# A change to a kernel

A Trainium2 kernel in raw Bass. Each change is traced through the code before it is run; then its result is given, and at the end why.

## The inputs

From the reference program:

~~~python
D_MODEL = 1024
BATCH = 1
SEQ = 512
DEPTH = 2
HEAD_DIM = 64
N_HEADS = D_MODEL // HEAD_DIM
N_KV_HEADS = 4
GRID_W = 64
NA_ROWS_MAX = 8
NA_COLS = 16
WINDOW = 128
BLOCK = 128
N_BUCKETS = 32
MAX_EXACT = 8
MAX_DISTANCE = 128
D_FF = 4 * D_MODEL
N_MIXERS = 2
N_A_LAYERS = (DEPTH + 1) // 2
N_B_LAYERS = DEPTH // 2
EPS = 1e-6
kernel_name = "hybrid_natten_swa_sqrelu_encoder"
_drawn_inputs = setup_inputs
def setup_inputs(seed: int = 0) -> dict:
    key = jax.random.key(seed)
    ks = jax.random.split(key, 14)
    f32 = jnp.float32
    D = D_MODEL
    kvd = N_KV_HEADS * HEAD_DIM
    res_scale = (2 * DEPTH) ** -0.5
    return {
        "x": jax.random.normal(ks[0], (BATCH, SEQ, D), f32),
        "mix_norm": 1.0 + 0.01 * jax.random.normal(ks[1], (DEPTH, D), f32),
        "mlp_norm": 1.0 + 0.01 * jax.random.normal(ks[2], (DEPTH, D), f32),
        "final_norm": 1.0 + 0.01 * jax.random.normal(ks[3], (D,), f32),
        "na_w_qkv": jax.random.normal(ks[4], (N_A_LAYERS, D, 3 * D), f32) * D ** -0.5,
        "na_rpb": 0.1 * jax.random.normal(ks[5], (N_A_LAYERS, N_HEADS, 2 * NA_ROWS_MAX - 1, 2 * NA_COLS - 1), f32),
        "na_w_o": jax.random.normal(ks[6], (N_A_LAYERS, D, D), f32) * D ** -0.5 * res_scale,
        "swa_w_qkv": jax.random.normal(ks[7], (N_B_LAYERS, D, D + 2 * kvd), f32) * D ** -0.5,
        "swa_sinks": 0.5 * jax.random.normal(ks[8], (N_B_LAYERS, N_HEADS), f32),
        "swa_w_o": jax.random.normal(ks[9], (N_B_LAYERS, D, D), f32) * D ** -0.5 * res_scale,
        "t5_rel_table": 0.1 * jax.random.normal(ks[10], (N_BUCKETS, N_HEADS), f32),
        "mlp_w_in": jax.random.normal(ks[11], (DEPTH, D, D_FF), f32) * D ** -0.5,
        "mlp_w_out": jax.random.normal(ks[12], (DEPTH, D_FF, D), f32) * D_FF ** -0.5 * res_scale,
    }
def setup_inputs(seed=0):
    import zlib
    import numpy as np
    out = dict(_drawn_inputs(seed))
    spreads = {}
    factors = {'mix_norm': 8.0,
     'mlp_norm': 6.749,
     'final_norm': 36.432,
     'na_rpb': 7.66,
     'swa_sinks': 8.0,
     't5_rel_table': 33.43}
    for name, (base, spread) in spreads.items():
        noise = np.random.default_rng([zlib.crc32(name.encode()), seed]).standard_normal(out[name].shape)
        drawn = base * np.exp(spread * noise) if base else spread * noise
        out[name] = __import__('jax').numpy.asarray(drawn.astype(out[name].dtype))
    for name, factor in factors.items():
        out[name] = (out[name] * factor).astype(out[name].dtype)
    return out
~~~

## The kernel

This version passes the check below. Parts that the changes do not touch are left out, as marked.

~~~python
import numpy as np
from contextlib import ExitStack
import concourse.bass as bass
from concourse import mybir
F32 = mybir.dt.float32
F32R = mybir.dt.float32r
ALU = mybir.AluOpType
ACT = mybir.ActivationFunctionType
P = 128
D, SEQ, FF = 1024, 512, 4096
HD, HEADS, KV = 64, 16, 4
ROWS, COLS = 8, 64
NA_COLS = 16
KT = D // P
PAIRS = HEADS // 2
QT = SEQ // P
# ... lines 17 to 21 left out
QC = COLS // QT
# ... lines 23 to 30 left out
RELS = 2 * P + 1
T5_W = P - QC + BAND
UNIT = 6 * P
CH_NA, CH_NAO, CH_MLP0 = 0, 24, 32
CH_SW, CH_SWO, CH_MLP1 = 96, 108, 116
CHUNKS = 180
GR_NA, GR_NAO, GR_MLP0, GR_SW, GR_SWO, GR_MLP1 = 0, 24, 32, 80, 92, 100
# ... lines 38 to 43 left out
NA_EARLY = [(0, 8), (8, 14), (14, 20)]
SPLIT_AFTER = {0: 5, 2: 6, 5: 7, 6: 8, 7: 9}
UNITS_NA = 2 * PAIRS
TI_NA, TI_MLP0, TI_SW, TI_MLP1 = 0, 16, 48, 58
NORMS = 5
class At:
    def __init__(self, a, b=0, i=None):
        self.a, self.b, self.i = a, b, i
    def __add__(self, n):
        return At(self.a + n, self.b, self.i)
    def __mul__(self, n):
        return At(self.a * n, self.b * n, self.i)
    @property
    def v(self):
        return self.a if self.i is None or self.b == 0 else self.i * self.b + self.a
    @property
    def half(self):
        return At(self.a // 2, self.b // 2, self.i)
    @property
    def odd(self):
        return self.a % 2
def encoder(nc, xT, wstream, gains, rpb, sinks, rel_table, na_mask, onehot, out):
    t5_dram = nc.dram_tensor("t5_shifted", (QC, HEADS, T5_W), F32, kind="Internal").ap()
    rpb_dram = nc.dram_tensor("rpb_shifted", (QC, HEADS, RPB_R, BIASC), F32, kind="Internal").ap()
    with ExitStack() as ctx:
        def sb(name, shape, dt=F32):
            return ctx.enter_context(nc.sbuf_tensor(name, shape, dt))
        def sem(name):
            return ctx.enter_context(nc.semaphore(name))
        x = sb("x_res", [P, KT, SEQ])
        h_hi, h_lo = sb("h_hi", [P, KT, SEQ], F32R), sb("h_lo", [P, KT, SEQ], F32R)
        w_raw = sb("w_raw", [P, 2, CHUNK])
        w_hi, w_lo = sb("w_hi", [P, 2, CHUNK], F32R), sb("w_lo", [P, 2, CHUNK], F32R)
# ... lines 77 to 85 stand in the diff
        bias_m = sb("bias_masked", [P, 2, QT, WC, ROWS])
        rpb_pad = sb("rpb_pad", [HEADS, RPB_R, PITCH])
        onehot_sb = sb("onehot_sb", [32, RELS])
        sqsum = sb("sqsum", [P, SEQ])
        rstd = sb("rstd", [P, SEQ])
# ... lines 91 to 95 left out
        sink, nsink = sb("sink", [P, HEADS]), sb("nsink", [P, HEADS])
        table = sb("table", [32, HEADS])
        nmax, rsum = sb("nmax", [P, 2, QT]), sb("rsum", [P, 2, QT])
        esink, rden = sb("esink", [P, 2, QT]), sb("rden", [P, 2, 2, 2, 1])
        t5_row = vT[0:HEADS, :]
        sw_sink, sw_nsink = sb("sw_sink", [P, 2, 2]), sb("sw_nsink", [P, 2, 2])
# ... lines 102 to 109 stand in the diff
        rpb_landed, rpb_stored, t5_stored = sem("rpb_landed"), sem("rpb_stored"), sem("t5_stored")
        na_bias_landed = [sem("na_bias_landed0"), sem("na_bias_landed1")]
        t5_bias_landed = [sem("t5_bias_landed0"), sem("t5_bias_landed1")]
        y_stored, sinks_placed, rpb_stored_odd = sem("y_stored"), sem("sinks_placed"), sem("rpb_stored_odd")
        filled, pool_filled, ident_made = sem("filled"), sem("pool_filled"), sem("ident_made")
        t5_product, t5_cleared, t5_made = sem("t5_product"), sem("t5_cleared"), sem("t5_made")
        nsink_made = sem("nsink_made")
        w_hi_made, w_split, w_used = sem("w_hi_made"), sem("w_split"), sem("w_used")
        acc_taken = sem("acc_taken")
        early_done = sem("early_done")
        squared, tile_hi, tile_split = sem("squared"), sem("tile_hi"), sem("tile_split")
        x_prepared, h_split, sq_cleared = sem("x_prepared"), sem("h_split"), sem("sq_cleared")
        stat_done, std_made, rstd_made = sem("stat_done"), sem("std_made"), sem("rstd_made")
        bias_made, logits_begun = sem("bias_made"), sem("logits_begun")
        scores_done, logits_made, probs_made = sem("scores_done"), sem("logits_made"), sem("probs_made")
# ... lines 125 to 131 stand in the diff
        half_tokens = [slice(0, SEQ // 2), slice(SEQ // 2, SEQ)]
        last_stats = [misc_ps[:].rearrange("p a b -> p (a b)")[:, 0:SEQ // 2],
                      pt_ps[:, 0:2, :].rearrange("p a b -> p (a b)")]
        LAST_G = GR_MLP1 + 24 + HALF + KT - 1
        def f32(ap):
            return ap.bitcast(F32)
# ... lines 138 to 141 left out
        def in_tiles(t):
            return t.rearrange("p (j r c) -> p j r c", j=QT, c=QC)
        def by_tile(t):
            return t.rearrange("p (r j c) -> p j r c", j=QT, c=QC)
        def window(j):
            return slice(WIN0[j] * ROWS, (WIN0[j] + WC) * ROWS)
# ... lines 148 to 153 stand in the diff
            at = (n % 2) * UNIT + blocks * P * hh
            return probs[:, at:at + blocks * P]
        def half_tiles(t, g):
            return by_tile(t)[:, 2 * g:2 * g + 2, :, :]
        def half_blocks(t, hh):
            return t[:, 256 * hh:256 * (hh + 1)]
        def sw_unit_by(p, n, by):
            return p + (n + by) // 4, (n + by) % 4
        def sw_bank(g):
            return misc_ps if g else o_ps
# ... lines 164 to 167 left out
        def _(sp):
            def load_weights(c):
                if c.a >= 2 or c.b:
                    sp.wait_ge(w_split, (c + -1).v)
                sp.dma_start(w_raw[:, c.odd, :], wstream[c.v]).then_inc(w_landed[c.odd], 16)
# ... lines 173 to 183 left out
            for c in range(0, QC, 2):
                sp.dma_start(rpb_dram[c], rpb_pad[:, :, QC - 1 - c:QC - 1 - c + BIASC]).then_inc(rpb_stored, 16)
# ... lines 186 to 195 left out
        def _(pool):
            nc.gpsimd.memset(rpb_pad[:], 0.0).then_inc(pool_filled, 1)
            nc.gpsimd.memset(ident[:], 0.0).then_inc(pool_filled, 1)
            pool.wait_ge(pool_filled, 2)
# ... lines 200 to 208 stand in the diff
            def load_na_bias(pair):
                heads = bass.ds((pair * 2).v, 2)
                if pair.a >= 2 or pair.b:
                    pool.wait_ge(bias_made, (pair * 2 + -2).v)
                for r in range(ROWS):
                    pool.dma_start(bias[QC * r:QC * (r + 1), pair.odd, :, :],
                                   rpb_dram[:, heads, ROWS - 1 - r:RPB_R - r, :].rearrange("c h r u -> c h (r u)")
                                   ).then_inc(na_bias_landed[pair.odd], 16)
            def masked_bias(pair, g):
                if g == 0:
                    pool.wait_ge(na_bias_landed[pair.odd], ((pair.half + 1) * (16 * ROWS)).v)
                if pair.a >= 1 or pair.b:
                    pool.wait_ge(logits_made, (pair * 2 + (g - 1)).v)
                for i in range(4):
                    rows, j = bias[:, pair.odd, i // 2, :].rearrange("p (r u) -> p r u", u=BIASC), 2 * g + i % 2
                    ins = nc.gpsimd.tensor_tensor(bias_m[:, g, i, :, :].rearrange("p c r -> p r c"),
                                                  rows[:, :, U0[j]:U0[j] + WC],
                                                  mask[:, j:j + 1, :].to_broadcast([P, ROWS, WC]), ALU.add)
                ins.then_inc(bias_made, 1)
            def load_t5_bias(pair):
                heads = bass.ds((pair * 2).v, 2)
                for a in range(P // QC):
                    at = P - QC - QC * a
                    pool.dma_start(bias[QC * a:QC * (a + 1), pair.odd, :, :], t5_dram[:, heads, at:at + BAND]
                                   ).then_inc(t5_bias_landed[pair.odd], 16)
            def place_sinks(pair):
                heads = bass.ds((pair * 2).v, 2)
                nc.gpsimd.tensor_copy(sw_sink[:, pair.odd, :], sink[:, heads])
                nc.gpsimd.tensor_copy(sw_nsink[:, pair.odd, :], nsink[:, heads]).then_inc(sinks_placed, 1)
# ... lines 238 to 246 stand in the diff
                    pair = At(n, 2, i)
                    load_na_bias(pair + 1)
                    masked_bias(pair, 0)
                    masked_bias(pair, 1)
# ... lines 251 to 253 left out
            for q in range(QC):
                pool.dma_start(t5_dram[q], t5_row[:, QC - 1 - q:QC - 1 - q + T5_W]).then_inc(t5_stored, 16)
            pool.wait_ge(bias_made, HEADS)
            pool.wait_ge(t5_stored, 16 * QC)
# ... lines 258 to 261 left out
            with pool.Fori(1, PAIRS // 2) as i:
                for n in range(2):
                    pair = At(n, 2, i)
                    pool.wait_ge(probs_made, (pair * 4 + (UNITS_NA - 4)).v)
# ... lines 266 to 269 left out
        def _(pe):
# ... lines 271 to 278 left out
            def part(c, g, tile, ks, k0=0, first=True, last=True, taken=False):
# ... lines 280 to 283 left out
                for k in ks:
                    b = slice(k * P, (k + 1) * P)
                    ins = product(acc[g.odd][:], (w_hi[:, c.odd, b], w_lo[:, c.odd, b]), tile(k0 + k),
# ... lines 287 to 290 left out
            def early_part(ch, gr, heads_before, start, stop):
                heads = 0
                for n in range(start, stop):
# ... lines 294 to 303 left out
                    bank = acc[g][:] if g < 2 else s_ps[:, g - 2, :]
                    odd = (ch + c) % 2
                    ins = product(bank, (w_hi[:, odd, b], w_lo[:, odd, b]), u_tile(k), k == 0, k == KT - 1)
# ... lines 307 to 319 left out
            def transpose_v(blocks):
                for n, src in enumerate(blocks):
                    ins = nc.tensor.transpose(misc_ps[:, n, :], src, ident[:])
                ins.then_inc(vt_done, 1)
            def head_products(dst, queries, keys):
                parts = (((u_hi, k_hi), True, False), ((u_hi, k_lo), False, False), ((u_lo, k_hi), False, True))
                for (a, b), start, stop in parts:
                    for hh in range(2):
                        s = slice(HD * hh, HD * (hh + 1))
                        ins = nc.tensor.matmul(dst(hh), a[s, queries[0], queries[1]], b[s, keys[0], keys[1]],
                                               start=start, stop=stop)
                return ins
            def na_scores(p, g):
                unit = p * 2 + g
                if unit.a >= 1:
                    pe.wait_ge(logits_made, unit.v)
                for jj in range(2):
                    j = 2 * g + jj
                    ins = head_products(lambda hh: s_ps[:, hh, 256 * jj:256 * (jj + 1)],
                                        (8 + p.odd, slice(P * j, P * (j + 1))), (p.odd, window(j)))
                ins.then_inc(scores_done, 1)
            def na_transpose(p, g):
                unit = p * 2 + g
                pe.wait_ge(probs_made, (unit + 1).v)
                if unit.a >= 1:
                    pe.wait_ge(pt_split, unit.v)
                for j in range(QT):
                    for b in range(2):
                        ins = nc.tensor.transpose(pt_ps[:, 2 * j + b, :], na_probs[:, j, b * P:(b + 1) * P],
                                                  ident[:])
                ins.then_inc(pt_done, 1)
            def values(dst, tiles, v_blocks, hh):
# ... lines 352 to 358 stand in the diff
                                           start=b == 0, stop=b == last)
                    if not b:
                        low()
                return ins
            def transpose_o(done, bank):
                pe.wait_ge(o_summed, (done + 1).v)
# ... lines 365 to 385 stand in the diff
            def na_step(m, dense=True, attend=True, before=True):
                p, c, g = m + -1, m * 3 + CH_NA, m * 3 + GR_NA
                def dense_part(n, half=None):
                    if dense and m.a == 0 and n == 0:
                        part_after_norm(c, g, 0)
                    elif dense:
                        part(c + n, g + n, h_tile, ALL if half is None else ALL[4 * half:4 * half + 4])
                    else:
                        start, stop = NA_EARLY[n]
                        middle = (start + stop) // 2
                        early_part(CH_NAO, GR_NAO, 0, middle if half == 1 else start, middle if half == 0 else stop)
# ... lines 397 to 406 stand in the diff
                if attend:
                    na_transpose(p, 0)
                    na_v_blocks(p, 1)
                    na_scores(p, 1)
                dense_part(1)
# ... lines 412 to 426 stand in the diff
                    part(At(ch + EARLY + n), At(gr + EARLY + n), u_tile, ALL, taken=True)
                for n in range(2, 4):
                    part(At(ch + EARLY + n), At(gr + EARLY + n), u_tile, ALL)
            def last_group(split):
                pe.wait_ge(tile_split, split + HALF)
                for n, t in enumerate(half_tokens):
                    pe.wait_ge(acc_taken, LAST_G + n - 1)
                    bank = acc[1 - n][:, t]
                    for c in range(2):
                        if n == 0:
                            pe.wait_ge(w_split, CHUNKS - 1 + c)
                        for k in range(BLOCKS):
# ... lines 439 to 441 left out
                            ins = product(bank, (w_hi[:, c, b], w_lo[:, c, b]), (u_hi[:, kk, t], u_lo[:, kk, t]),
# ... lines 443 to 447 left out
                    ins.then_inc(w_used, 1)
# ... lines 449 to 488 left out
            def sw_transpose(p, n):
                unit = sw_unit(p, n)
# ... lines 491 to 493 left out
                for hh in range(2):
                    for b in range(SW_BLOCKS[n][1]):
                        ins = nc.tensor.transpose(pt_ps[:, at, :], sw_probs(n, hh)[:, b * P:(b + 1) * P], ident[:])
                        at += 1
                ins.then_inc(pt_done, 1)
            def sw_values(p, n):
# ... lines 500 to 503 left out
                for hh in range(2):
                    ins = values(sw_bank(n // 2)[:, 2 * hh + n % 2, :], range(nb * hh, nb * hh + nb),
# ... lines 506 to 512 left out
            def sw_step(m, before=True, last=None):
                p, c, g = m + -1, m + (CH_SW + 4), m + (GR_SW + 4)
                def dense_part(n):
                    if last == 8:
                        early_part(CH_SWO, GR_SWO, HEADS, n + 4, n + 5)
                    elif n < 4:
                        part(c, g, h_tile, [4 + n])
                    elif last == 7:
                        early_part(CH_SWO, GR_SWO, HEADS, n - 4, n - 3)
                    else:
                        part(c + 1, g + 1, h_tile, [n - 4])
# ... lines 524 to 538 left out
            na_step(At(0), attend=False)
            na_step(At(1), before=False)
            with pe.Fori(0, 3) as i:
                for n in range(2):
# ... lines 543 to 551 stand in the diff
            part(At(CH_SW + 2), At(GR_SW + 2), h_tile, ALL)
            sw_v_blocks(0)
            part(At(CH_SW + 3), At(GR_SW + 3), h_tile, ALL)
            part(At(CH_SW + 4), At(GR_SW + 4), h_tile, ALL)
            sw_v_blocks(1)
            part(At(CH_SW + 5), At(GR_SW + 5), h_tile, range(4))
            pe.wait_ge(v_split, UNITS_NA + 2)
# ... lines 559 to 572 left out
        def _(act):
            def split_weights(c):
                if c.a >= 2:
                    act.wait_ge(w_used, (c + -1).v)
                act.wait_ge(w_landed[c.odd], ((c.half + 1) * 16).v)
                nc.scalar.copy(w_hi[:, c.odd, :], w_raw[:, c.odd, :]).then_inc(w_hi_made, 1)
# ... lines 579 to 591 left out
            def load_sqrt():
                nc.scalar.activation(one[:, 0:1], ones[:, 0:1], ACT.Sqrt)
            def deviation(n):
                act.wait_ge(stat_done, n + 1)
                nc.scalar.activation(rstd[:], flat(misc_ps[:]), ACT.Sqrt, bias=eps[:], scale=1.0 / D
                                     ).then_inc(std_made, 1)
            def tile_high(g, e, dst, square=None, order=None):
                act.wait_ge(acc_taken, (g + 1).v)
                src = scaled[:, e.odd, :]
                if square is not None:
                    nc.scalar.activation(src, src, ACT.Square).then_inc(squared, 1)
                    act.wait_ge(squared, (square + 1).v)
                if order is not None:
                    dst, src = order[0](dst), order[1](src)
                nc.scalar.copy(dst, src).then_inc(tile_hi, 1)
            def v_high(batch, dst):
                act.wait_ge(vt_done, (batch + 1).v)
                nc.scalar.copy(dst, misc_ps[:].rearrange("p n (h d) -> p n h d", h=2)).then_inc(v_hi_made, 1)
            def exponent(src, slot, i):
                return nc.scalar.activation(src, src, ACT.Exp, bias=nmax[:, slot, i:i + 1], scale=-1.0,
                                            accum_out=rsum[:, slot, i:i + 1])
# ... lines 613 to 657 stand in the diff
            def output_projection(ch, gr, norm):
                split_weights(At(ch + EARLY))
                for k in range(KT):
                    prepare_x(norm, At(k), lambda: act.wait_ge(acc_taken, gr + k + 1))
                    if k in SPLIT_AFTER:
                        split_weights(At(ch + SPLIT_AFTER[k]))
                load_sqrt()
# ... lines 665 to 709 left out
            def sw_exp(p, n, hh):
# ... lines 711 to 713 left out
                else:
                    act.wait_ge(logits_made, (sw_unit(p, n) + 1).v)
                ins = exponent(sw_probs(n, hh), g, 2 * hh + n % 2)
                if hh == 1:
                    ins.then_inc(probs_made, 1)
            def sw_sinks(p, g):
                if g == 0:
                    act.wait_ge(sinks_placed, (p + 1).v)
                for hh in range(2):
                    s = slice(2 * hh, 2 * hh + 2)
                    ins = nc.scalar.activation(esink[:, g, s], nmax[:, g, s], ACT.Exp, bias=sw_sink[:, p.odd, hh:hh + 1])
                ins.then_inc(esink_made, 1)
# ... lines 726 to 732 stand in the diff
                    sw_exp(p, n, 0)
                    if n == 0 and before:
                        sw_o_high(p + -1, 0)
                    if n == 2 and before:
# ... lines 737 to 750 left out
            for k in range(KT):
                prepare_x(0, At(k), lambda: act.wait_ge(x_landed[k], 16))
                if k == 5:
                    split_weights(At(1))
            na_step(At(0), attend=False)
            na_step(At(1), before=False)
            with act.Fori(0, 3) as i:
# ... lines 758 to 763 stand in the diff
            deviation(2)
            split_weights(At(CH_SW + 2))
            tile_high(At(GR_SW), At(TI_SW), k_hi[:, 0, :])
            split_weights(At(CH_SW + 3))
# ... lines 768 to 786 left out
        def _(dve):
            def split_weights(c):
                dve.wait_ge(w_hi_made, (c + 1).v)
                nc.vector.tensor_tensor(w_lo[:, c.odd, :], w_raw[:, c.odd, :], f32(w_hi[:, c.odd, :]),
                                        ALU.subtract).then_inc(w_split, 1)
# ... lines 792 to 809 left out
            def scale(c, g, dst, factor, op=ALU.mult, order=lambda t: t):
# ... lines 811 to 817 left out
            def tile_low(e, dst, hi, order=(lambda t: t, lambda t: t)):
                dve.wait_ge(tile_hi, (e + 1).v)
                nc.vector.tensor_tensor(order[0](dst), order[1](scaled[:, e.odd, :]), order[0](f32(hi)),
                                        ALU.subtract).then_inc(tile_split, 1)
            def v_low(batch, s):
                dve.wait_ge(v_hi_made, (batch + 1).v)
                nc.vector.tensor_tensor(v_lo[:, s, :, :], misc_ps[:].rearrange("p n (h d) -> p n h d", h=2),
                                        f32(v_hi[:, s, :, :]), ALU.subtract).then_inc(v_split, 1)
            def pt_low(unit, blocks):
                dve.wait_ge(pt_hi_made, (unit + 1).v)
                nc.vector.tensor_tensor(pt_lo[:, 0:blocks, :], pt_ps[:, 0:blocks, :], f32(pt_hi[:, 0:blocks, :]),
                                        ALU.subtract).then_inc(pt_split, 1)
            def o_sum(done, unit, g, bank, dens):
                dve.wait_ge(pv_done, (unit + 1).v)
                parts = bank[:].rearrange("p i (t d) -> p i d t", t=2)
                dens(g)
                nc.vector.tensor_reduce(o_raw[:].rearrange("p h j d -> p (h j) d"), parts, mybir.AxisListType.X, ALU.add).then_inc(o_added, 1)
# ... lines 835 to 859 stand in the diff
            def na_logits(p, g):
                unit = p * 2 + g
                dve.wait_ge(scores_done, (unit + 1).v)
                dve.wait_ge(bias_made, (unit + 1).v)
                if unit.a >= 1:
                    dve.wait_ge(pt_done, unit.v)
                dve.sem_inc(logits_begun, 1)
# ... lines 867 to 894 stand in the diff
                    tile_low(e, k_lo[:, m.odd, :], k_hi[:, m.odd, :], (by_column, tokens))
                if attend:
                    if not dense:
                        split_weights(At(CH_NAO + 2))
# ... lines 899 to 904 left out
            def add_to_x(c, g, k):
                dve.wait_ge(w_used, (c + 1).v)
                nc.vector.tensor_tensor(x[:, k.v, :], acc[g.odd][:], x[:, k.v, :], ALU.add).then_inc(acc_taken, 1)
            def add_early(ch, done_before, k):
# ... lines 909 to 912 left out
                bank = acc[k][:] if k < 2 else s_ps[:, k - 2, :]
                nc.vector.tensor_tensor(x[:, k, :], bank, x[:, k, :], ALU.add).then_inc(acc_taken, 1)
            def output_projection(ch, gr, norm):
                def add(k):
                    if k < EARLY:
                        add_early(ch, 0 if norm == 1 else EARLY - 1, k)
                    else:
                        add_to_x(At(ch + k), At(gr + k), At(k))
                split_weights(At(ch + EARLY))
                add(0)
                for k in range(KT):
                    if k < EARLY - 1:
                        add(k + 1)
                    elif k >= EARLY:
                        add(k)
                    finish_x(norm, At(k))
                    if k in SPLIT_AFTER:
                        split_weights(At(ch + SPLIT_AFTER[k]))
            def last_norm():
                def add(n):
# ... lines 933 to 936 left out
                def reciprocal(n):
                    t = half_tokens[n]
                    dve.wait_ge(std_made, NORMS + n)
                    nc.vector.reciprocal(rstd[:, t], rstd[:, t]).then_inc(rstd_made, 1)
                    dve.wait_ge(rstd_made, NORMS + n)
# ... lines 942 to 988 left out
            def sw_logits(p, n):
                unit = sw_unit(p, n)
                dve.wait_ge(scores_done, (unit + 1).v)
                if n == 0:
                    dve.wait_ge(t5_bias_landed[p.odd], ((p.half + 1) * (16 * P // QC)).v)
                    dve.wait_ge(sinks_placed, (p + 1).v)
                dve.wait_ge(pt_done, (unit + -1).v)
# ... lines 996 to 998 left out
                for hh in range(2):
                    ins = logits(sw_probs(n, hh), s_ps[:, hh, 0:nb * P], bias[:, p.odd, hh, at:at + nb * P], sw_nsink[:, p.odd, hh:hh + 1],
                                 n // 2, 2 * hh + n % 2)
                    if hh == 0:
                        ins.then_inc(first_logits, 1)
                ins.then_inc(logits_made, 1)
            def sw_o_sum(p, g):
                done = p * 2 + (HEADS + g)
                def dens(g):
                    dve.wait_ge(esink_made, (p * 2 + (g + 1)).v)
                    nc.vector.tensor_tensor(dens_of(rden, g), rsum[:, g, :], esink[:, g, :], ALU.add).then_inc(den_made, 1)
                    made = p * 4 + (HEADS + 2 * g)
                    dve.wait_ge(den_made, (made + 1).v)
                    nc.vector.reciprocal(dens_of(rden, g), dens_of(rden, g)).then_inc(den_made, 1)
                    dve.wait_ge(den_made, (made + 2).v)
                o_sum(done, sw_unit(p, 2 * g + 1), g, sw_bank(g), dens)
# ... lines 1015 to 1021 stand in the diff
                tile_low(m + (TI_SW + 2), u_lo[:, 8 + m.odd, :], u_hi[:, 8 + m.odd, :])
            def sw_step(m, before=True, dense=True):
                p = m + -1
                for n in range(4):
                    sw_logits(p, n)
                    if n == 0 and before:
                        sw_o_low(p + -1, 0)
                    if n == 1 and before:
                        sw_o_sum(p + -1, 1)
                    if n == 2 and before:
# ... lines 1032 to 1041 stand in the diff
                        split_weights(m + (CH_SW + 5))
                    if n == 3 and not dense:
                        split_weights(m + (CH_SW + 6))
            nc.vector.memset(ones[:], 1.0).then_inc(filled, 1)
# ... lines 1046 to 1054 left out
            dve.wait_ge(consts_landed, 16 * 2)
            nc.vector.tensor_scalar(nsink[:], sink[:], -1.0, None, ALU.mult).then_inc(nsink_made, 1)
# ... lines 1057 to 1065 left out
            nc.vector.tensor_copy(t5_row[:, P - 1:P - 1 + RELS], flat(misc_ps[:])[0:HEADS, 0:RELS]).then_inc(t5_made, 1)
# ... lines 1067 to 1171 left out
~~~

## The check

Each version is built for the chip and then run in the instruction-level simulator with its race detector on. The run must end, and the outputs must be finite and agree with the reference within bounds. A version can fail by a data race, a semaphore race, a deadlock, NaN or inf, wrong values, a read of memory that it has not written, or a refusal by the build. The simulator fills memory that was never written with NaN and refuses most reads of bytes that still belong to an earlier tile.

## Change 1, to the kernel above

~~~diff
--- before.py
+++ after.py
@@ -77,9 +77,11 @@
         u_hi, u_lo = sb("u_hi", [P, HALF, SEQ], F32R), sb("u_lo", [P, HALF, SEQ], F32R)
         k_hi, k_lo = sb("k_hi", [P, 2, SEQ], F32R), sb("k_lo", [P, 2, SEQ], F32R)
         v_parts = sb("v_parts", [P, 8, 2, 2, HD], F32R)
-        v_hi, v_lo = v_parts[:, :, :, 0, :], v_parts[:, :, :, 1, :]
+        v_quarters = v_parts[:].rearrange("p n h t d -> p n (h t) d")
+        v_hi, v_lo = v_quarters[:, :, 0:4:3, :], v_quarters[:, :, 1:3, :]
         o_raw, o_tok = sb("o_raw", [P, 2, 2, HD]), sb("o_tok", [P, 2, 2, HD])
-        pt_hi, pt_lo = sb("pt_hi", [P, 8, P], F32R), sb("pt_lo", [P, 8, P], F32R)
+        pt_parts = sb("pt_parts", [P, 2, 8, P], F32R)
+        pt_hi, pt_lo = pt_parts[:, 0, :, :], pt_parts[:, 1, :, :]
         bias = sb("bias_pairs", [P, 2, 2, BAND])
         probs = sb("probs", [P, 2 * UNIT])
         vT = sb("vT", [P, SEQ])
@@ -102,8 +104,8 @@
         acc = [ctx.enter_context(nc.psum_tensor(f"acc{n}", [P, SEQ], F32)) for n in range(2)]
         s_ps = ctx.enter_context(nc.psum_tensor("s_ps", [P, 2, 512], F32))
         pt_ps = ctx.enter_context(nc.psum_tensor("pt_ps", [P, 8, P], F32))
-        o_ps = ctx.enter_context(nc.psum_tensor("o_ps", [P, QT, P], F32))
-        misc_ps = ctx.enter_context(nc.psum_tensor("misc_ps", [P, QT, P], F32))
+        om_ps = ctx.enter_context(nc.psum_tensor("om_ps", [P, 2, QT, P], F32))
+        o_ps, misc_ps = om_ps[:, 0, :, :], om_ps[:, 1, :, :]
         w_landed = [sem("w_landed0"), sem("w_landed1")]
         x_landed = [sem(f"x_landed{k}") for k in range(KT)]
         gain_landed, consts_landed, table_landed = sem("gain_landed"), sem("consts_landed"), sem("table_landed")
@@ -125,7 +127,8 @@
         pt_done, pt_hi_made, pt_split, pv_done = sem("pt_done"), sem("pt_hi_made"), sem("pt_split"), sem("pv_done")
         o_added, o_summed, ot_done, esink_made = sem("o_added"), sem("o_summed"), sem("ot_done"), sem("esink_made")
         vt_done, v_hi_made, v_split = sem("vt_done"), sem("v_hi_made"), sem("v_split")
-        den_made = sem("den_made")
+        den_made, exp_made, na_first_logits = sem("den_made"), sem("exp_made"), sem("na_first_logits")
+        o_shifted = sem("o_shifted")
         first_logits = sem("first_logits")
         o_hi_made, o_split = sem("o_hi_made"), sem("o_split")
         y_made = sem("y_made")
@@ -148,6 +151,9 @@
         def flat(t):
             return t.rearrange("p a b -> p (a b)")
         last_square = probs[:, SEQ:2 * SEQ]
+        o_far = o_raw[:].rearrange("p h j d -> p (h j d)").rearrange("p (j n) -> p j n", j=2)
+        o_t = o_tok[:].rearrange("p h j d -> p (h j d)").rearrange("p (j n) -> p j n", j=2)
+        TOP, BOTTOM = slice(0, HD), slice(HD, P)
         na_probs = probs[:, 0:QT * ROWS * WC].rearrange("p (j n) -> p j n", j=QT)
         def sw_probs(n, hh):
             blocks = SW_BLOCKS[n][1]
@@ -200,9 +206,6 @@
             nc.gpsimd.affine_select(out=ident[:], in_=ident[:], compare_op=ALU.not_equal, fill=1.0, base=0,
                                     pattern=[[-1, P]], channel_multiplier=1).then_inc(ident_made, 1)
             pool.dma_start(mask[:], na_mask).then_inc(consts_landed, 16)
-            pool.dma_start(sink[:], sinks.partition_broadcast(P)).then_inc(consts_landed, 16)
-            pool.dma_start(table[:], rel_table).then_inc(table_landed, 16)
-            pool.dma_start(onehot_sb[:], onehot).then_inc(table_landed, 16)
             pool.wait_ge(rpb_landed, 16)
             for c in range(1, QC, 2):
                 pool.dma_start(rpb_dram[c], rpb_pad[:, :, QC - 1 - c:QC - 1 - c + BIASC]).then_inc(rpb_stored_odd, 16)
@@ -238,9 +241,12 @@
             pool.wait_ge(rpb_stored, 16 * QC // 2)
             pool.wait_ge(rpb_stored_odd, 16 * QC // 2)
             load_na_bias(At(0))
+            load_na_bias(At(1))
+            pool.dma_start(sink[:], sinks.partition_broadcast(P)).then_inc(consts_landed, 16)
+            pool.dma_start(table[:], rel_table).then_inc(table_landed, 16)
+            pool.dma_start(onehot_sb[:], onehot).then_inc(table_landed, 16)
             pool.wait_ge(consts_landed, 16 * 2)
             masked_bias(At(0), 0)
-            load_na_bias(At(1))
             masked_bias(At(0), 1)
             with pool.Fori(0, PAIRS // 2 - 1) as i:
                 for n in range(1, 3):
@@ -352,7 +358,8 @@
                 last = len(tiles) - 1
                 for b, (t, n) in enumerate(zip(tiles, v_blocks)):
                     def low():
-                        nc.tensor.matmul(dst[:, 0:HD], pt_lo[:, t, :], v_hi[:, n, hh, :], start=False, stop=False)
+                        nc.tensor.matmul(dst[:, HD * hh:HD * (hh + 1)], pt_lo[:, t, :], v_hi[:, n, hh, :], start=False,
+                                         stop=False)
                     if b:
                         low()
                     ins = nc.tensor.matmul(dst, pt_hi[:, t, :], v_parts[:, n, hh, :, :].rearrange("p a b -> p (a b)"),
@@ -365,21 +372,27 @@
                 for jj in range(2):
                     ins = nc.tensor.transpose(bank[:, jj, :], o_tok[:, jj, :, :].rearrange("p a b -> p (a b)"), ident[:])
                 ins.then_inc(ot_done, 1)
+            def outputs_read(units):
+                pe.wait_ge(o_summed, units.v)
             def na_values(p, g):
                 unit = p * 2 + g
                 pe.wait_ge(pt_split, (unit + 1).v)
-                pe.wait_ge(v_split, (unit + 1).v)
+                pe.wait_ge(v_split, (p * 2 + 2).v)
                 if unit.a >= 1:
-                    pe.wait_ge(o_split, unit.v)
-                for i in range(4):
-                    hh, j = i // 2, 2 * g + i % 2
-                    ins = values(o_ps[:, i, :], [2 * i, 2 * i + 1], [2 * j, 2 * j + 1], hh)
+                    outputs_read(unit)
+                for jj in range(2):
+                    for hh in range(2):
+                        for b in range(2):
+                            ins = nc.tensor.matmul(om_ps[:, jj, 2 * hh:2 * hh + 2, :],
+                                                   v_parts[:, 2 * (2 * g + jj) + b, hh, :, :].rearrange("p a b -> p (a b)"),
+                                                   pt_parts[:, :, 2 * (2 * hh + jj) + b, :], start=b == 0, stop=b == 1)
                 ins.then_inc(pv_done, 1)
             def na_v_blocks(p, batch):
                 if batch == 0:
                     pe.wait_ge(acc_taken, (p * 3 + (GR_NA + 3)).v)
                     if p.a >= 1:
                         pe.wait_ge(v_split, (p * 2).v)
+                        outputs_read(p * 2)
                 else:
                     pe.wait_ge(v_split, (p * 2 + 1).v)
                 transpose_v([vT[:, window(2 * batch + j)][:, P * b:P * (b + 1)] for j in range(2) for b in range(2)])
@@ -397,10 +410,8 @@
                 if attend:
                     pe.wait_ge(tile_split, (p * 2 + (TI_NA + 2)).v)
                     na_scores(p, 0)
+                    dense_part(0, 0)
                     na_v_blocks(p, 0)
-                if attend and before:
-                    dense_part(0, 0)
-                    transpose_o(p * 2 + -1, o_ps)
                     dense_part(0, 1)
                 else:
                     dense_part(0)
@@ -412,15 +423,13 @@
                 if attend:
                     na_values(p, 0)
                     na_transpose(p, 1)
-                    dense_part(2, 0)
-                    transpose_o(p * 2, o_ps)
-                    dense_part(2, 1)
+                dense_part(2)
+                if attend:
                     na_values(p, 1)
-                else:
-                    dense_part(2)
             def output_projection(ch, gr, heads_before, start, bank):
                 early_part(ch, gr, heads_before, start, LAST_OUT)
-                transpose_o(At(heads_before + HEADS - 1), bank)
+                if bank is not None:
+                    transpose_o(At(heads_before + HEADS - 1), bank)
                 early_part(ch, gr, heads_before, LAST_OUT, len(EARLY_BLOCKS))
                 for n in range(2):
                     pe.wait_ge(acc_taken, gr + n + 1)
@@ -543,9 +552,10 @@
                     na_step(At(2 + n, 2, i))
             na_step(At(8), dense=False)
             pe.wait_ge(table_landed, 16 * 2)
+            outputs_read(At(UNITS_NA))
             nc.tensor.matmul(flat(misc_ps[:])[0:HEADS, 0:RELS], table[:], onehot_sb[:], start=True,
                              stop=True).then_inc(t5_product, 1)
-            output_projection(CH_NAO, GR_NAO, 0, NA_EARLY[-1][1], o_ps)
+            output_projection(CH_NAO, GR_NAO, 0, NA_EARLY[-1][1], None)
             mlp(CH_MLP0, GR_MLP0, TI_MLP0, 1)
             part_after_norm(At(CH_SW), At(GR_SW), 2)
             part(At(CH_SW + 1), At(GR_SW + 1), h_tile, ALL)
@@ -613,45 +623,62 @@
             def pt_high(unit, blocks):
                 act.wait_ge(pt_done, (unit + 1).v)
                 nc.scalar.copy(pt_hi[:, 0:blocks, :], pt_ps[:, 0:blocks, :]).then_inc(pt_hi_made, 1)
-            def o_high(done, tile, g, grid, bank):
-                act.wait_ge(ot_done, (done + 1).v)
-                dst, src = u_hi[:, tile.v, :], bank[:, 0:2, :]
-                if grid:
-                    dst, src = half_tiles(dst, g), src.rearrange("p j (r c) -> p j r c", c=QC)
-                else:
-                    dst, src = half_blocks(dst, g), flat(src)
-                nc.scalar.copy(dst, src).then_inc(o_hi_made, 1)
+            def na_o_shift(p, g):
+                unit = p * 2 + g
+                act.wait_ge(pv_done, (unit + 1).v)
+                if unit.a >= 1:
+                    act.wait_ge(o_summed, unit.v)
+                nc.scalar.copy(o_far[TOP, :, :], om_ps[BOTTOM, :, 0, :])
+                nc.scalar.copy(o_far[BOTTOM, :, :], om_ps[TOP, :, 2, :]).then_inc(o_shifted, 1)
             def na_o_high(p, g):
-                o_high(p * 2 + g, p, g, True, o_ps)
+                unit = p * 2 + g
+                act.wait_ge(o_summed, (unit + 1).v)
+                nc.scalar.copy(half_tiles(u_hi[:, p.v, :], g),
+                               o_t.rearrange("p j (r c) -> p j r c", c=QC)).then_inc(o_hi_made, 1)
             def na_exp(p, g):
                 unit = p * 2 + g
-                act.wait_ge(logits_made, (unit + 1).v)
+                act.wait_ge(na_first_logits, (unit + 1).v)
                 for i in range(4):
+                    if i == 2:
+                        act.wait_ge(logits_made, (unit + 1).v)
                     ins = exponent(na_probs[:, i, :], g, i)
+                ins.then_inc(exp_made, 1)
+            def na_normalise(p, g):
+                unit = p * 2 + g
+                act.wait_ge(den_made, (unit + 1).v)
+                for i in range(4):
+                    ins = nc.scalar.activation(na_probs[:, i, :], na_probs[:, i, :], ACT.Copy,
+                                               scale=rden[:, g, i // 2, i % 2, :])
                 ins.then_inc(probs_made, 1)
             def na_step(m, dense=True, attend=True, before=True):
                 p, c, g = m + -1, m * 3 + CH_NA, m * 3 + GR_NA
                 if attend:
-                    v_high(p * 2, v_hi[:, 0:4, :, :])
+                    if before:
+                        na_o_shift(p + -1, 1)
                     na_exp(p, 0)
                     if before:
                         na_o_high(p + -1, 1)
+                    na_normalise(p, 0)
+                    v_high(p * 2, v_hi[:, 0:4, :, :])
+                if dense and m.a == 0:
+                    load_sqrt()
+                    deviation(0)
+                if attend:
+                    pt_high(p * 2, 8)
+                    v_high(p * 2 + 1, v_hi[:, 4:8, :, :])
                 if dense:
-                    if m.a == 0:
-                        load_sqrt()
-                        deviation(0)
                     split_weights(c + 2)
                     tile_high(g, m * 2 + TI_NA, u_hi[:, 8 + m.odd, :], order=(in_tiles, by_tile))
                 if attend:
-                    pt_high(p * 2, 8)
-                    v_high(p * 2 + 1, v_hi[:, 4:8, :, :])
                     na_exp(p, 1)
+                    na_normalise(p, 1)
                 if dense:
                     split_weights(c + 3)
                     tile_high(g + 1, m * 2 + (TI_NA + 1), k_hi[:, m.odd, :], order=(by_column, tokens))
                 if attend:
                     if not dense:
                         split_weights(At(CH_NAO + 2))
+                    na_o_shift(p, 0)
                     pt_high(p * 2 + 1, 8)
                     na_o_high(p, 0)
                 split_weights(c + 4 if dense else At(CH_NAO + 3))
@@ -726,7 +753,8 @@
             def sw_pt_high(p, n):
                 pt_high(sw_unit(p, n), 2 * SW_BLOCKS[n][1])
             def sw_o_high(p, g):
-                o_high(p * 2 + (HEADS + g), p, g, False, sw_bank(g))
+                act.wait_ge(ot_done, (p * 2 + (g + 1)).v)
+                nc.scalar.copy(half_blocks(u_hi[:, p.v, :], g), flat(sw_bank(g)[:, 0:2, :])).then_inc(o_hi_made, 1)
             def sw_step(m, before=True, dense=True):
                 p = m + -1
                 for n in range(4):
@@ -758,6 +786,7 @@
                 for n in range(2):
                     na_step(At(2 + n, 2, i))
             na_step(At(8), dense=False)
+            na_o_shift(At(7), 1)
             na_o_high(At(7), 1)
             output_projection(CH_NAO, GR_NAO, 1)
             mlp(CH_MLP0, GR_MLP0, TI_MLP0, 0, 1)
@@ -835,25 +864,30 @@
                 dve.wait_ge(o_added, (done + 1).v)
                 nc.vector.tensor_tensor(o_tok[:].rearrange("p j h d -> p h j d"), o_raw[:],
                                         rden[:, g, :, :, :].to_broadcast([P, 2, 2, HD]), ALU.mult).then_inc(o_summed, 1)
-            def o_low(done, tile, g, grid, bank):
-                dve.wait_ge(o_hi_made, (done + 1).v)
-                hi, lo, src = f32(u_hi[:, tile.v, :]), u_lo[:, tile.v, :], bank[:, 0:2, :]
-                if grid:
-                    hi, lo = half_tiles(hi, g), half_tiles(lo, g)
-                    src = src.rearrange("p j (r c) -> p j r c", c=QC)
-                else:
-                    hi, lo, src = half_blocks(hi, g), half_blocks(lo, g), flat(src)
-                nc.vector.tensor_tensor(lo, src, hi, ALU.subtract).then_inc(o_split, 1)
             def dens_of(t, g):
                 return t[:, g, :, :, :].rearrange("p a b c -> p (a b c)")
+            def na_inverse(p, g):
+                unit = p * 2 + g
+                dve.wait_ge(exp_made, (unit + 1).v)
+                nc.vector.reciprocal(dens_of(rden, g), rsum[:, g, :]).then_inc(den_made, 1)
             def na_o_sum(p, g):
                 unit = p * 2 + g
-                def dens(g):
-                    nc.vector.reciprocal(dens_of(rden, g), rsum[:, g, :]).then_inc(den_made, 1)
-                    dve.wait_ge(den_made, (unit + 1).v)
-                o_sum(unit, unit, g, o_ps, dens)
+                dve.wait_ge(pv_done, (unit + 1).v)
+                dve.wait_ge(o_shifted, (unit + 1).v)
+                if unit.a >= 1:
+                    dve.wait_ge(o_split, unit.v)
+                nc.vector.tensor_tensor(o_t[TOP, :, :], om_ps[TOP, :, 0, :], o_far[TOP, :, :], ALU.add)
+                nc.vector.tensor_tensor(o_t[BOTTOM, :, :], om_ps[BOTTOM, :, 3, :], o_far[BOTTOM, :, :],
+                                        ALU.add).then_inc(o_added, 1)
+                dve.wait_ge(o_added, (unit + 1).v)
+                nc.vector.tensor_tensor(o_t[TOP, :, :], om_ps[TOP, :, 1, :], o_t[TOP, :, :], ALU.add)
+                nc.vector.tensor_tensor(o_t[BOTTOM, :, :], om_ps[BOTTOM, :, 2, :], o_t[BOTTOM, :, :],
+                                        ALU.add).then_inc(o_summed, 1)
             def na_o_low(p, g):
-                o_low(p * 2 + g, p, g, True, o_ps)
+                unit = p * 2 + g
+                dve.wait_ge(o_hi_made, (unit + 1).v)
+                nc.vector.tensor_tensor(half_tiles(u_lo[:, p.v, :], g), o_t.rearrange("p j (r c) -> p j r c", c=QC),
+                                        half_tiles(f32(u_hi[:, p.v, :]), g), ALU.subtract).then_inc(o_split, 1)
             def logits(dst, scores, add, start, slot, i):
                 return nc.vector.tensor_tensor_reduce(out=dst, in0=scores, in1=add, scale=-1.0, scalar=start,
                                                       op0=ALU.add, op1=ALU.min, accum_out=nmax[:, slot, i:i + 1])
@@ -867,28 +901,34 @@
                 for i in range(4):
                     ins = logits(na_probs[:, i, :], s_ps[:, i // 2, 256 * (i % 2):256 * (i % 2 + 1)],
                                  bias_m[:, g, i, :, :].rearrange("p c r -> p (c r)"), -LOWEST, g, i)
+                    if i == 1:
+                        ins.then_inc(na_first_logits, 1)
                 ins.then_inc(logits_made, 1)
             def na_step(m, dense=True, attend=True, before=True):
                 p, c, g = m + -1, m * 3 + CH_NA, m * 3 + GR_NA
                 if attend:
+                    na_logits(p, 0)
                     if before:
                         na_o_sum(p + -1, 1)
-                    na_logits(p, 0)
-                    v_low(p * 2, slice(0, 4))
+                    na_inverse(p, 0)
                     if before:
                         na_o_low(p + -1, 1)
+                    v_low(p * 2, slice(0, 4))
                 if dense:
                     if m.a == 0:
                         reciprocal_deviation(0)
                     e = m * 2 + TI_NA
                     scale_tile(c, g, e, HD ** -0.5)
-                    split_weights(c + 2)
-                    tile_low(e, u_lo[:, 8 + m.odd, :], u_hi[:, 8 + m.odd, :], (in_tiles, by_tile))
                 if attend:
+                    na_logits(p, 1)
                     pt_low(p * 2, 8)
                     v_low(p * 2 + 1, slice(4, 8))
-                    na_logits(p, 1)
                 if dense:
+                    split_weights(c + 2)
+                if attend:
+                    na_inverse(p, 1)
+                if dense:
+                    tile_low(e, u_lo[:, 8 + m.odd, :], u_hi[:, 8 + m.odd, :], (in_tiles, by_tile))
                     e = m * 2 + (TI_NA + 1)
                     scale_tile(c + 1, g + 1, e, 1.0)
                     split_weights(c + 3)
@@ -1015,7 +1055,9 @@
             def sw_pt_low(p, n):
                 pt_low(sw_unit(p, n), 2 * SW_BLOCKS[n][1])
             def sw_o_low(p, g):
-                o_low(p * 2 + (HEADS + g), p, g, False, sw_bank(g))
+                dve.wait_ge(o_hi_made, (p * 2 + (HEADS + g + 1)).v)
+                nc.vector.tensor_tensor(half_blocks(u_lo[:, p.v, :], g), flat(sw_bank(g)[:, 0:2, :]),
+                                        half_blocks(f32(u_hi[:, p.v, :]), g), ALU.subtract).then_inc(o_split, 1)
             def scale_queries(m):
                 scale_tile(m + (CH_SW + 4), m + (GR_SW + 4), m + (TI_SW + 2), HD ** -0.5)
             def queries_low(m):
@@ -1032,10 +1074,10 @@
                         sw_o_low(p + -1, 1)
                     if n == 2 and dense:
                         scale_queries(m)
+                    if n == 3 and dense:
+                        queries_low(m)
                     if n == 3:
                         sw_o_sum(p, 0)
-                    if n == 3 and dense:
-                        queries_low(m)
                     if before or n >= 1:
                         sw_pt_low(*sw_unit_by(p, n, -1))
                     if n == 0:
~~~

### Trace

1. The hunks in order, facts only.
- Buffers: `v_hi`/`v_lo` become quarters 0,3 and 1,2 of `v_parts`; `pt_hi`/`pt_lo` become halves of `pt_parts`.
- PSUM: `o_ps`, `misc_ps` become the two halves of `om_ps`.
- New semaphores `exp_made`, `na_first_logits`, `o_shifted`; new views `o_far` (on `o_raw`), `o_t` (on `o_tok`), `TOP`, `BOTTOM`.
- Pool: the sink, table and onehot DMAs move behind `load_na_bias(At(0))` and `load_na_bias(At(1))`.
- PE: `values` puts the low product in column half `hh`; `na_values` uses V as the stationary operand; new `outputs_read`; NA `transpose_o` calls go; `na_step` is reordered; a wait precedes the T5 matmul.
- ACT: `na_o_shift`, a new `na_o_high`, `na_exp` split over two waits, `na_normalise`, `na_step` reordered, one shift after pair 7, `sw_o_high` inlined with a smaller `ot_done` count.
- DVE: `na_inverse`, a four-add `na_o_sum`, new `na_o_low`, early increment in `na_logits`, `na_step` reordered, `sw_o_low` inlined, `queries_low` ahead of `sw_o_sum(p, 0)`.

2. Layout of V. With `(h t)` merged, `0:4:3` gives quarters 0 and 3, and `1:3` gives 1 and 2. Head 0 holds [hi, lo], head 1 [lo, hi]. Both views have shape [P, 8, 2, 64], as `v_high` and `v_low` need. In SW, `pt_lo` × `v_hi` goes to columns `HD*hh`, the hi half, and `o_sum` reduces over `t`. The sum is unchanged.

3. Arithmetic of `na_values`. The stationary operand is [128 keys, 128 (t d)], the moving one `pt_parts[:, :, tile, :]` is [128, 2, 128], so the output is [128, 2, 128]: 256 columns in bank `jj`. Tile `2*(2*hh+jj)+b` matches `na_transpose`, which stores probability row i = 2hh+jj at 2i+b. V block `2*(2g+jj)+b` matches window 2g+jj.
Head 0 needs top(0) + bottom(0) + top(1); head 1 needs bottom(2) + top(2) + bottom(3). `na_o_shift` brings bottom(0) to TOP and top(2) to BOTTOM. `na_o_sum` adds om 0 and 1 on TOP, 3 and 2 on BOTTOM. All terms are present once; lo×lo is dropped.

4. Accumulation flags. One group in bank jj (hh=0) ends before the next one's `start=b == 0` clears the bank's bits. The Trainium skill's PSUM page says that only bits are cleared, and that a group open in the same bank would be harmed. None is open. Each jj half is 4×128×4 = 2048 bytes, one bank; acc 2 + s 2 + pt 2 + om 2 = 8 banks.

5. Does `na_values` overwrite V transposes in `misc_ps`? Bank 1 now carries outputs too. `pe.wait_ge(v_split, (p * 2 + 2).v)` makes both batches' reads complete first. For p=0: v_split ≥ 2. In the other direction, `na_v_blocks(p, 0)` has `outputs_read(p * 2)`: p=1 needs o_summed ≥ 2, p=7 needs 14. `na_values(p, 1)` needs o_summed ≥ 2p+1. T5 writes `misc_ps` after o_summed ≥ 16. Each closes.

6. ACT against DVE on `om_ps`. DVE waits `o_shifted` ≥ unit+1, so the shift's two reads precede its adds. ACT's next shift waits o_summed ≥ unit, so `o_far` is free as well. `o_t` is rewritten after o_split ≥ unit, which follows `o_low`, which follows `o_hi_made`. The second adds read `o_t` after `o_added` ≥ unit+1; the increment sits on the later of the two first adds, in a FIFO engine. ACT moves 64 partitions from 64 to 0 and from 0 to 64, on quadrant starts. Each DVE add takes one PSUM and one SBUF operand on the same start. The operands are legal.

7. Softmax. `na_first_logits` fires after i=1. ACT then handles rows 0,1 while DVE writes rows 2,3: disjoint columns of `na_probs` and `nmax`. At i=2 ACT waits `logits_made`. `na_normalise` reads the exponentials after `den_made` ≥ unit+1, which comes through `exp_made`, so the ACT read-after-write is ordered. `rden[:, g, i // 2, i % 2, :]` is element i of the flattened four, [P, 1]. Reuse of `rsum` and `rden` on the next pair is behind those two waits. `den_made` still counts one per NA unit, so SW's `p * 4 + (HEADS + 2 * g)` holds.

8. Reuse of `pt_parts` and `v_parts`. `pt_high(2p+1)` waits for a transpose issued after `na_values(p, 0)`; the next pair's waits for one after `na_values(p, 1)`. PE matmuls complete in program order by the skill's TensorE page. `v_high(2p+2)` likewise follows `na_v_blocks(p+1, 0)`.

9. Deadlock over a middle step, m=4, p=3.
- PE: scores 6; half of dense 0; V batch 6 (o_summed ≥ 6); rest of dense 0; transpose 6; V batch 7; scores 7; dense 1; values 6; transpose 7; dense 2; values 7.
- DVE: logits 6, o_sum 5, inverse 6, o_low 5, v_low 6, scale, logits 7, pt_low 6, v_low 7, split, inverse 7, tile_low.
- ACT: shift 5, exp 6, o_high 5, normalise 6, v_high 6, pt_high 6, v_high 7, split, tile_high, exp 7, normalise 7, split, tile_high, shift 6, pt_high 7, o_high 6.
o_sum 5 needs pv_done 6 (values 5, previous step) and shift 5, first on ACT. Scores 7 need only v_split 7 from v_low 6. Exp 7 precedes nothing that inverse 7 needs except tile_high, fed by the earlier scale. Values 7 need o_summed 7 from shift 6, which needs values 6. No cycle appears. The DVE tail (lines 899 to 904) is left out; its calls `pt_low` and `na_o_sum(p, 0)` depend on the two PE instructions that both precede dense 2.

10. First and last trips. m=0 has no attend; `deviation(0)` still precedes its split. m=1 has p=0, unit.a=0, so the o_summed and o_split waits are skipped. At m=8 the half early part now precedes V batch 14; an o_split of 14 would come from o_low 13, which does not need that batch. ACT's added `na_o_shift(At(7), 1)` gives `o_shifted` 16.

11. Is T5 a cycle? PE waits o_summed ≥ 16 before `t5_product`; DVE's `na_o_sum(At(7), 1)` must come before its own wait for that product. Lines 1057 to 1065 are left out, so the order is not shown. Nothing printed puts it behind the T5 copy.

12. Moved DMAs. Pool waits there only for the rpb semaphores; `load_na_bias(At(1))` has a<2 and no wait. The sink lands before `masked_bias` passes `consts_landed` ≥ 32, and `nsink` waits for the same count. Table and onehot are read after `table_landed` ≥ 32.

13. SW counts. NA no longer increments `ot_done`, and `sw_o_high` waits p*2+g+1, counting SW only. `o_hi_made` and `o_split` still have 16 from NA, and `sw_o_low` uses HEADS+g+1. `queries_low` needs a `tile_hi` whose source was scaled at n=2; ACT's line for it is left out, but nothing printed makes it wait for `sw_o_sum(p, 0)`.

14. Weighing. No race, wrong sum or illegal operand was found. The riskiest new access is `na_values` writing bank 1 of `om_ps`, closed by `v_split` ≥ 2p+2 and `outputs_read`. The remaining doubt is the unseen DVE order at T5, a possible hang. The forecast is a pass.

Verdict before the run: it passes the check (chance of passing: 75 in 100).

### Result

The version passed the check. It also gave the right result on a Trainium2 chip.

## Why change 1 passed

A near version failed with a data race:

~~~text
RaceCondition: Single-core race (core 0)
WRITE(o_tok) without proper synchronization with prior op READ(o_tok) which is DVE instruction #64, but this WRITE is only synchronized with DVE instructions through #63.
Prior Instruction I-5113 : DVE TensorTensor wait:S[o_hi_made]>=1 out=[dt.float32r@u_lo_set:[[8192, 128], [16, 2], [64, 8], [1, 16]]] in=[dt.float32@o_tok_set:[[256, 128], [1, 256]], dt.float32@u_hi_set:[[8192, 128], [16, 2], [64, 8], [1, 16]]] op=AluOpType.subtract  update:S[o_split]++1
[cut]
~~~

From that version to this one:

~~~diff
--- before.py
+++ after.py
@@ -875,4 +875,6 @@
                 dve.wait_ge(pv_done, (unit + 1).v)
                 dve.wait_ge(o_shifted, (unit + 1).v)
+                if unit.a >= 1:
+                    dve.wait_ge(o_split, unit.v)
                 nc.vector.tensor_tensor(o_t[TOP, :, :], om_ps[TOP, :, 0, :], o_far[TOP, :, :], ALU.add)
                 nc.vector.tensor_tensor(o_t[BOTTOM, :, :], om_ps[BOTTOM, :, 3, :], o_far[BOTTOM, :, :],
~~~

The place where the near version broke is the reuse of `o_tok`, through its view `o_t`. `na_o_low` now reads `o_t` on DVE, and the next unit's first add in `na_o_sum` overwrites it on DVE. Between them stands `dve.wait_ge(o_split, unit.v)`; for unit 1 it asks for `o_split` ≥ 1, the increment of unit 0's `na_o_low`.

The near version lacked exactly that wait. Its message names the prior read: I-5113, a DVE subtract waiting `o_hi_made` ≥ 1, reading `o_tok` and raising `o_split`. That is `na_o_low` of unit 0. The message does not identify the write; it is likely the first add of unit 1. The other two waits, on `pv_done` and `o_shifted`, come through PE and ACT and do not include that DVE read.

The rule comes from the message and the repair, which adds a DVE wait: a DVE write needs synchronization with an earlier DVE read, and queue order alone did not count.

In the kernel before the change, `o_low` read the bank, not `o_tok`. PE's transposes read `o_tok` ahead of the next `na_values` in PE's program order, so the next `pv_done` came behind them; `pe.wait_ge(o_split, unit.v)` in `na_values` put it behind `o_low` as well. The change removed that wait and the NA transposes.

This version passed on the chip; no chip run of the near version is given.

The trace in hindsight. Step 6 decided it: it names the `o_t` rewrite "after o_split ≥ unit", the wait the near version lacked.

Step 9 is false where it says "Exp 7 precedes nothing that inverse 7 needs except tile_high": exp 7 is itself what inverse 7 needs (`exp_made` ≥ 8), and the first `tile_high` comes before exp 7. It is also false in "Scores 7 need only v_split 7 from v_low 6": `na_scores` itself waits for `logits_made` ≥ 7, from logits 6, and the `v_split` wait belongs to V batch 7 ahead of it on PE, as does the `probs_made` ≥ 7 wait of transpose 6. All of these come from work that DVE and ACT issue before logits 7, so no cycle follows.

Step 10 is false in "so the o_summed and o_split waits are skipped" for p=0: only g=0 skips them. At g=1 `unit.a` is 1, so `outputs_read` and the `o_split` wait ask for 1. That `o_split` wait is the one the near version lacked.

Steps 9, 11 and 13 rested partly on left-out DVE and ACT lines. The pass settles that no hang arises at the T5 product.

To carry over. When a change makes a DVE instruction read a buffer that a later DVE instruction overwrites, check that between them DVE has a wait that covers that read, directly or through other engines, or an explicit drain, and recheck it where an old wait is removed.
